# A change to a kernel

A Trainium2 kernel in raw Bass. Each change is traced through the code before it is run; then its result is given, and at the end why.

## The inputs

From the reference program:

~~~python
D_MODEL = 1024
BATCH = 1
SEQ = 2048
DEPTH = 2
DEC_BATCH = 8
DEC_SEQ = 1
PAST_LEN = 8192
PAGE_SIZE = 128
MIX_WIDTH = D_MODEL
A_HEADS = 8
A_HEAD_DIM = MIX_WIDTH // 2 // A_HEADS
A_WIDTH = A_HEADS * A_HEAD_DIM
Q_BLOCK = 128
B_GROUPS = 8
B_WIDTH = MIX_WIDTH - A_WIDTH
B_GROUP_DIM = B_WIDTH // B_GROUPS
B_CHUNK = 128
C_HEADS = 4
C_WIDTH = MIX_WIDTH
C_HEAD_DIM = C_WIDTH // C_HEADS
C_CHUNK = 128
CONV_W = 4
N_ATTN_LAYERS = (DEPTH + 1) // 2
N_MLSTM_LAYERS = DEPTH // 2
EVEN_COLS = 4 * A_WIDTH + A_HEADS + 3 * B_WIDTH
ODD_COLS = 3 * C_WIDTH + 2 * C_HEADS
EPS = 1e-6
kernel_name = "fox_gmlp_mlstm_hybrid_step"
F32 = jnp.float32
~~~

The reference program's inputs, by name, type and shape:

~~~text
x_prompt: float32 [1, 2048, 1024]
x_sample: float32 [8, 1, 1024]
cache_k: float32 [1, 640, 128, 8, 64]
cache_v: float32 [1, 640, 128, 8, 64]
cache_logf: float32 [1, 640, 128, 8]
state_c: float32 [1, 8, 4, 256, 256]
state_n: float32 [1, 8, 4, 256]
state_m: float32 [1, 8, 4]
state_conv: float32 [1, 8, 3, 1024]
page_table: int32 [8, 64]
norm_g: float32 [2, 1024]
final_g: float32 [1024]
even_w_in: float32 [1, 1024, 3592]
even_b_f: float32 [1, 8]
gmlp_ln_g: float32 [1, 512]
gmlp_ln_b: float32 [1, 512]
gmlp_w_s: float32 [1, 8, 128, 128]
gmlp_b_s: float32 [1, 8, 128]
even_w_out: float32 [1, 1024, 1024]
odd_w_in: float32 [1, 1024, 3080]
odd_b_i: float32 [1, 4]
odd_b_f: float32 [1, 4]
conv_w: float32 [1, 4, 1024]
conv_b: float32 [1, 1024]
mlstm_w_q: float32 [1, 4, 256, 256]
mlstm_w_k: float32 [1, 4, 256, 256]
mlstm_w_v: float32 [1, 4, 256, 256]
mlstm_norm_g: float32 [1, 1024]
mlstm_skip: float32 [1, 1024]
odd_w_out: float32 [1, 1024, 1024]
~~~

## The kernel

This version passes the check below. Parts that the changes do not touch are left out, as marked.

~~~python
import concourse.bass as bass
from concourse import mybir
from contextlib import ExitStack
F32 = mybir.dt.float32
BF16 = mybir.dt.bfloat16
I32 = mybir.dt.int32
ALU = mybir.AluOpType
ACT = mybir.ActivationFunctionType
AX = mybir.AxisListType
P = 128
D = 1024
KC = D // P
SEQ = 2048
NT = SEQ // P
NB = 8
PAGES = 64
N_PHYS = 640
AH, AD = 8, 64
AW = AH * AD
BW = 512
BG = 8
# ... lines 22 to 26 left out
NEG = -1e30
# ... lines 28 to 30 left out
def wait_stage(eng, stage, tile, back=0, per_tile=1, nth=None):
    nth = per_tile if nth is None else nth
    eng.wait_ge(stage, (tile + (LEAD - back)) * per_tile + nth)
def wait_dma(eng, stage, tile, back=0, dmas=1):
# ... lines 35 to 37 left out
        self.sem, self.names = sem, names
# ... lines 39 to 42 left out
class Scope:
# ... lines 44 to 51 left out
    def sb(self, name, shape, dt=F32):
        return self.stack.enter_context(self.nc.sbuf_tensor(f"{self.tag}_{name}", shape, dt))
    def ps(self, name, shape=(P, 512), dt=F32):
        return self.stack.enter_context(self.nc.psum_tensor(f"{self.tag}_{name}", list(shape), dt))
    def sem(self, name):
        self.taken.append(self.nc.alloc_semaphore(name=f"{self.tag}_{name}"))
        return self.taken[-1]
    def sems(self, names):
        return {n: self.sem(n) for n in names.split()}
def even_project(nc, io, keep):
    with ExitStack() as stack:
# ... lines 63 to 86 left out
        pages = s.sb("pages", [1, NB * PAGES], I32)
# ... lines 88 to 97 left out
        with ExitStack() as st2:
# ... lines 99 to 101 left out
            const = s2.sem("const")
# ... lines 103 to 125 left out
            def _(pool):
# ... lines 127 to 148 left out
                nc.gpsimd.affine_select(out=w_s_in[:], in_=w_s_in[:], compare_op=ALU.is_ge, fill=0.0, base=0,
                                        pattern=[[0, BG], [-1, P]], channel_multiplier=1).then_inc(step.sem, 1)
# ... lines 151 to 228 left out
                    op = nc.tensor.transpose(TR[g // 4][:, (g % 4) * P:(g % 4 + 1) * P], w_s_in[:, g, :], keep["ident"][:])
# ... lines 230 to 232 left out
                    op = nc.tensor.transpose(TR[0][:, k * NB:(k + 1) * NB], xs[:, k * P:(k + 1) * P], keep["ident"][0:NB, 0:NB])
# ... lines 234 to 243 left out
        with ExitStack() as st2:
# ... lines 245 to 254 left out
            GROUPS = 16
# ... lines 256 to 263 left out
            def _(sp):
# ... lines 265 to 271 left out
                def body(t, pair, r, last):
# ... lines 273 to 279 left out
                    for g in range(GROUPS):
                        wait_stage(sp, fr[g % 4], t, per_tile=USES, nth=g // 4)
                        for j in range(2):
                            page = sp.value_load(pages[0:1, bass.ds(t * 32 + (2 * g + j), 1)], min_val=0, max_val=N_PHYS - 1)
# ... lines 284 to 350 left out
            def _(dve):
# ... lines 352 to 365 left out
                def body(t, pair, r, last):
# ... lines 367 to 373 left out
                    def total(g):
# ... lines 375 to 377 left out
                        first = r * 32 + 2 * g
                        dst = keep["scores"][:, bass.ds(pair, 1), :, first:first + 2].rearrange("p a h g -> p (a g) h")
# ... lines 380 to 429 left out
            def _(pe):
                for n in ("turned", "p_vb", "p_u", "p_zb", "p_za", "p_q", "p_k", "p_v", "p_fg", "p_mix"):
                    pe.sem_inc(st[n], LEAD)
                def turn(t, slot):
                    wait_stage(pe, st["xn"], t)
                    wait_stage(pe, st["xT"], t, back=1)
                    for k in range(KC):
                        op = nc.tensor.transpose(TR[k // 4][:, (k % 4) * P:(k % 4 + 1) * P], x_in[slot][:, k * P:(k + 1) * P], keep["ident"][:])
                    op.then_inc(st["turned"], 1)
# ... lines 439 to 466 left out
def decode_softmax(nc, io, keep):
    HG = AH * PAGES
    with ExitStack() as st:
        s = Scope(nc, st, "dm")
        rows = s.sb("rows", [P, 4, D])
# ... lines 472 to 483 left out
        total = s.sb("total", [P, NB * AH])
        B = [s.ps(f"B{i}") for i in range(8)]
        loads = s.sems("idx rows")
# ... lines 487 to 493 left out
        scores = keep["scores"]
# ... lines 495 to 531 left out
        def _(act):
# ... lines 533 to 541 left out
            for i in range(4):
                for h in range(2):
                    dst = lf[:, 2 * i:2 * i + 2, 256 * h:256 * h + 256].rearrange("p b (h g) -> p h b g", h=4)
                    op = nc.scalar.activation(dst, B[2 * i + h][:].rearrange("p (h b g) -> p h b g", h=4, b=2), ACT.Copy)
            op.then_inc(step.sem, 1)
            step.wait(act, "negc")
            nc.scalar.activation(keep["negc"][:].rearrange("p t h -> p h t"), B[0][:, 0:P].rearrange("p (h t) -> p h t", t=NT), ACT.Copy, scale=-1.0).then_inc(step.sem, 1)
            step.wait(act, "exps")
            nc.scalar.activation(flat, flat, ACT.Exp).then_inc(step.sem, 1)
        @block.vector
        def _(dve):
# ... lines 553 to 562 left out
            nc.vector.tensor_copy(total[:], l4[:, :, PAGES - 1:PAGES].rearrange("p n g -> p (n g)")).then_inc(step.sem, 1)
# ... lines 564 to 570 left out
            step.wait(dve, "bias")
# ... lines 572 to 580 left out
            nc.vector.tensor_scalar(diag[:], keep["ident"][0:NB * AH, 0:NB * AH], mx1[:], None, ALU.mult).then_inc(step.sem, 1)
            step.wait(dve, "minus")
            nc.vector.tensor_tensor(flat, flat, B[2][:, 0:NB * AH].unsqueeze(2).to_broadcast([P, NB * AH, PAGES + 1]), ALU.subtract).then_inc(step.sem, 1)
# ... lines 584 to 586 left out
            nc.vector.reciprocal(total[:], B[3][:, 0:NB * AH]).then_inc(step.sem, 1)
            step.wait(dve, "norm")
            nc.vector.tensor_tensor(flat, flat, total[:].unsqueeze(2).to_broadcast([P, NB * AH, PAGES + 1]), ALU.mult).then_inc(step.sem, 1)
        @block.tensor
        def _(pe):
            pe.wait_ge(loads["rows"], 64)
            step.wait(pe, "turn")
            for i in range(4):
                for h in range(AH):
                    op = nc.tensor.transpose(B[2 * i + h // 4][:, (h % 4) * P:(h % 4 + 1) * P], rows[:, i, h:D:AH], keep["ident"][:])
# ... lines 597 to 599 left out
                nc.tensor.matmul(B[b][:], keep["after"][:], lf[:, b, :], start=True, stop=False)
                op = nc.tensor.matmul(B[b][:], keep["ones"][:], later[:, b, :], start=False, stop=True)
# ... lines 602 to 604 left out
            nc.tensor.matmul(B[0][:, 0:P], keep["ones"][:], pincl[:], start=False, stop=True).then_inc(step.sem, 1)
            step.wait(pe, "turn_max")
            nc.tensor.transpose(B[1][0:NB * AH, 0:P], mx[:], keep["ident"][:]).then_inc(step.sem, 1)
            step.wait(pe, "spread")
            nc.tensor.matmul(B[2][:, 0:NB * AH], keep["ones"][0:NB * AH, :], diag[:], start=True, stop=True).then_inc(step.sem, 1)
            step.wait(pe, "spread_sums")
            nc.tensor.matmul(B[3][:, 0:NB * AH], keep["ones"][:], mx[:], start=True, stop=True).then_inc(step.sem, 1)
def attend(nc, io, keep):
    with ExitStack() as st:
        s = Scope(nc, st, "at")
        w_out, w_in = keep["w_out"], keep["w_out_in"]
        HP = AH // 2
        GR = SEQ // 512
        UN = GR * HP
        KT = s.sb("KT", [P, HP, SEQ])
        QT = [s.sb(f"QT{i}", [P, 512]) for i in range(3)]
# ... lines 621 to 630 stand in the diff
        cT = s.sb("cT", [P, SEQ], BF16)
        cpc = PT[0][:].rearrange("p a n -> p (a n)").bitcast(BF16).rearrange("p (t c) -> p t c", c=P)
        pc = s.sb("pc", [P, 4, P], BF16)
        sel = s.sb("sel", [P, HP, P], BF16)
        ones_bf = s.sb("ones_bf", [P, P], BF16)
        m_qk = s.sb("m_qk", [P, 2, P], BF16)
        m_kq = s.sb("m_kq", [P, 2, P], BF16)
        cres = s.sb("cres", [P, NT, 2, HP])
        mpart = s.sb("mpart", [P, 4, 2, GR])
        nm = s.sb("nm", [P, 4, 2])
# ... lines 641 to 652 stand in the diff
        lowered, limited = s.sem("lowered"), s.sem("limited")
# ... lines 654 to 662 stand in the diff
        for u in range(UN):
            first.append(first[-1] + count(u))
        STEPS = first[UN]
        TAIL = 8
        unit_of = [u for u in range(UN) for _ in range(count(u))]
        def slot1(n):
            u = unit_of[n]
            qi, b = divmod(n - first[u], u // HP + 1)
            return u, qi, b, 512 if b < u // HP else (qi + 1) * P
        def slot2(i):
            u = unit_of[i]
            j = i - first[u]
            lo = P * max(0, j - 4 * (u // HP))
            return u, j, lo, 512 - lo
        p1_end = []
# ... lines 678 to 682 left out
        y_at = [range(0) for _ in range(STEPS + TAIL)]
        for g in range(GR - 1):
            start, room = first[4 * (g + 1)] + 3, 2 * count(4 * (g + 1)) - 3
            for k in range(8):
                i = start + k * room // 8
                y_at[i] = range(8 * g + k, 8 * g + k + 1)
        for k in range(TAIL):
            y_at[STEPS + k] = range(8 * (GR - 1) + k, 8 * (GR - 1) + k + 1)
        turns = [("k", t, 0) for t in range(4)] + [("c", g, 0) for g in range(GR)] + [("q", u, 0) for u in range(2)] + [("m", 0, 0)]
        t_end = [len(turns)]
# ... lines 693 to 709 stand in the diff
                u, j = slot2(i)[:2]
                g, hp = u // HP, u % HP
                events = [("q", u + 2, 0)] if u + 2 < UN else []
                if hp == 0:
                    events = [("x", 4 * g + t, 0) for t in range(4)] + events
                elif hp < 3 and g + 1 < GR:
                    events = [("k", 4 * g + 2 + 2 * hp + t, 0) for t in range(2)] + events
# ... lines 717 to 736 stand in the diff
        loads = [e for e, (kind, _, _) in enumerate(turns) if kind in "kqx"]
        load_no = {e: n for n, e in enumerate(loads)}
        def y_bank(y):
            k = y - 8 * (GR - 1)
            return (Y[:], S1[:, 0, :], S1[:, 1, :], S2[:, 0, :])[k % 4 if k > 0 else 0]
        main = st.enter_context(ExitStack())
        block = main.enter_context(nc.Block())
# ... lines 744 to 784 stand in the diff
            nc.gpsimd.memset(pc[:], 0.0).then_inc(c_const, 1)
# ... lines 786 to 793 stand in the diff
                    nc.gpsimd.affine_select(out=m_qk[rows, half, :], in_=m_qk[rows, half, :], compare_op=ALU.is_ge, fill=NEG,
                                            base=-64 * half, pattern=[[1, P]], channel_multiplier=-1).then_inc(const, 1)
                    nc.gpsimd.affine_select(out=m_kq[rows, half, :], in_=m_kq[rows, half, :], compare_op=ALU.is_ge, fill=NEG,
                                            base=64 * half, pattern=[[-1, P]], channel_multiplier=1).then_inc(const, 1)
                    n += 2
                for hp in range(HP):
                    nc.gpsimd.affine_select(out=sel[rows, hp, :], in_=ones_bf[rows, :], compare_op=ALU.is_ge, fill=0.0,
                                            base=-3 * hp, pattern=[[0, P]], channel_multiplier=1).then_inc(const, 1)
                    n += 1
            pool.wait_ge(const, n)
            for hh in range(2):
                rows = slice(64 * hh, 64 * hh + 64)
# ... lines 806 to 822 stand in the diff
        def _(act):
            def evacuate(e):
                kind, a, half = turns[e]
# ... lines 826 to 831 stand in the diff
                    nc.scalar.activation(QT[a % 3][:], T[:], ACT.Copy).then_inc(evac, 1)
                elif kind == "c":
                    nc.scalar.activation(cT[:, 512 * a:512 * a + 512], T[:], ACT.Copy).then_inc(evac, 1)
                else:
                    at = slice((a % 4) * P, (a % 4 + 1) * P)
                    if kind == "x" and a // 4 >= 2 - half:
                        act.wait_ge(projected, 8 * (a // 4 - 1 + half))
                    if kind == "k":
                        dst = KT[:, :, a * P:(a + 1) * P]
                    else:
                        dst = yB[:, :, at] if half else yA[(a // 4) % 2][:, :, at]
                    nc.scalar.activation(dst, T[:].rearrange("p (k n) -> p k n", k=4), ACT.Copy).then_inc(evac, 1)
# ... lines 844 to 860 stand in the diff
        def _(dve):
# ... lines 862 to 867 stand in the diff
            nc.vector.tensor_tensor(cres[:], by_pair(keep["negc"][:]), c_piece(0), ALU.subtract).then_inc(c_split, 1)
            dve.wait_ge(c_split, 2)
            nc.vector.tensor_copy(c_piece(1), cres[:]).then_inc(c_split, 1)
            dve.wait_ge(c_split, 3)
            nc.vector.tensor_tensor(cres[:], cres[:], c_piece(1), ALU.subtract).then_inc(c_split, 1)
            dve.wait_ge(c_split, 4)
            nc.vector.tensor_copy(c_piece(2), cres[:]).then_inc(c_split, 1)
            def maximum(n):
                u, qi, b, width = slot1(n)
                dve.wait_ge(q_scored, 2 * (n + 1))
                if n == first[u] and u:
                    dve.wait_ge(lowered, u)
                nc.vector.tensor_reduce(mpart[:, qi, :, b], S1[:, :, 0:width], AX.X, ALU.max).then_inc(maxed, 1)
                if n + 1 == first[u + 1]:
                    limit(u)
            def limit(u):
                g = u // HP
                dve.wait_ge(maxed, first[u + 1])
# ... lines 886 to 889 left out
                if u:
                    dve.wait_ge(turned, m_turn[u - 1] + 1)
# ... lines 892 to 896 left out
                dve.wait_ge(limited, 5 * u + 3)
                nc.vector.tensor_tensor(nm[:], nm[:], m_piece(1), ALU.subtract).then_inc(limited, 1)
                dve.wait_ge(limited, 5 * u + 4)
                nc.vector.tensor_copy(m_piece(2), nm[:]).then_inc(limited, 1)
            def gate(u):
# ... lines 902 to 929 stand in the diff
                nc.vector.tensor_tensor(xh[y % 2][:], xh[y % 2][:], y_bank(y), ALU.add).then_inc(h_ready, 1)
# ... lines 931 to 948 stand in the diff
        def _(pe):
            halves = (slice(0, 64), slice(64, 128))
            def turn(e):
                kind, a, half = turns[e]
# ... lines 953 to 962 stand in the diff
                        op = nc.tensor.matmul(T[:, t * P:(t + 1) * P], pc[:, t, :], keep["ident_bf"][:], start=True, stop=True)
                elif kind == "c":
                    pe.wait_ge(c_split, 5)
                    for t in range(4):
# ... lines 967 to 975 stand in the diff
                g, hp = u // HP, u % HP
# ... lines 977 to 983 stand in the diff
                    nc.tensor.matmul(S1[:, hh, 0:width], QT[u % 3][rows, qi * P:(qi + 1) * P], KT[rows, hp, 512 * b:512 * b + width],
                                     start=True, stop=False, skip_group_check=True)
                for hh, rows in enumerate(halves):
                    op = nc.tensor.matmul(S1[:, hh, 0:width], sel[rows, hp, :], cT[rows, 512 * b:512 * b + width],
                                          start=False, stop=True, skip_group_check=True)
# ... lines 989 to 997 left out
            def score_keys(i):
                u, j, lo, n = slot2(i)
                g, hp = u // HP, u % HP
                if i:
                    pe.wait_ge(exped, 2 * i)
# ... lines 1003 to 1005 left out
                if j >= 4 * g:
                    for half in range(2):
                        for hh, rows in enumerate(halves):
                            nc.tensor.matmul(S2[:, hh, 64 * half:64 * half + 64], m_kq[rows, half, :],
                                             keep["ident_bf"][rows, 64 * hh:64 * hh + 64], start=False, stop=False, skip_group_check=True)
                if j == 0:
                    pe.wait_ge(evac, m_turn[u] + 1)
                for hh, rows in enumerate(halves):
                    nc.tensor.matmul(S2[:, hh, 0:n], ones_bf[rows, :], mT[u % 2][rows, lo:512],
                                     start=False, stop=True, skip_group_check=True).then_inc(k_scored, 1)
            def product(i):
# ... lines 1017 to 1033 stand in the diff
                if y == 0:
                    pe.wait_ge(w_in, 16 * KC)
                if y % 8 == 0:
                    pe.wait_ge(gated, HP * (g + 1))
                    pe.wait_ge(evac, x_turn[4 * g + 3, 1] + 1)
                    if g == GR - 1:
                        pe.wait_ge(exped, 2 * STEPS)
                        pe.wait_ge(maxed, STEPS)
                need = y if y <= 8 * (GR - 1) else max(8 * (GR - 1) + 1, y - 3)
                if need:
                    pe.wait_ge(h_ready, need)
# ... lines 1045 to 1047 left out
            for e in range(t_end[0] - 1):
                turn(e)
            for n in range(first[1]):
                score_queries(n)
            turn(t_end[0] - 1)
            for i in range(STEPS):
                score_keys(i)
# ... lines 1055 to 1077 stand in the diff
                turn(e)
        main.close()
        with ExitStack() as st2:
            s2 = Scope(nc, st2, "as")
            step = Chain(s2.sem("step"), "order turn self_v add_v gate turn_y yT project residual".split())
            load, stored = s2.sem("load"), s2.sem("stored")
            attT = rc[:, 0:4 * NB].rearrange("p (c b) -> p c b", b=NB)
            rows, xs, vs, own = yA[0][0:NB, 0:2, :].rearrange("p a n -> p (a n)"), yA[1][0:NB, 0:2, :].rearrange("p a n -> p (a n)"), stage[0][0:NB, :], stage[1][0:NB, :]
# ... lines 1086 to 1089 left out
            def _(sp):
                sp.dma_start(rows, io["s_mixed"]).then_inc(load, 16)
# ... lines 1092 to 1097 left out
            def _(act):
                step.wait(act, "yT")
                nc.scalar.activation(sT, Y[:, 0:KC * NB].rearrange("p (k b) -> p k b", b=NB), ACT.Copy).then_inc(step.sem, 1)
            @block.vector
            def _(dve):
# ... lines 1103 to 1105 left out
                nc.vector.tensor_tensor(v3(own), v3(vs), keep["s_self"][:].unsqueeze(2).to_broadcast([NB, AH, AD]), ALU.mult).then_inc(step.sem, 1)
                step.wait(dve, "add_v")
                nc.vector.tensor_tensor(own, own, T[0:NB, :], ALU.add).then_inc(step.sem, 1)
                step.wait(dve, "gate")
                nc.vector.scalar_tensor_tensor(rows[:, 0:AW], own, 0.5, rows[:, 0:AW], ALU.mult, ALU.mult).then_inc(step.sem, 1)
# ... lines 1111 to 1113 left out
            def _(pe):
                step.wait(pe, "turn")
                for c in range(4):
                    op = nc.tensor.transpose(T[0:NB, c * P:(c + 1) * P], attT[:, c, :], keep["ident"][:])
# ... lines 1118 to 1120 left out
                    op = nc.tensor.transpose(Y[:, k * NB:(k + 1) * NB], rows[:, k * P:(k + 1) * P], keep["ident"][0:NB, 0:NB])
# ... lines 1122 to 1127 left out
def mlstm(nc, io, keep):
    with ExitStack() as st:
# ... lines 1130 to 1142 left out
        with ExitStack() as st2:
# ... lines 1144 to 1170 left out
            loads, const = s2.sem("loads"), s2.sem("const")
# ... lines 1172 to 1184 left out
            half = lambda t_: t_.rearrange("p (h e d) -> p h e d", h=2, e=2)
# ... lines 1186 to 1227 left out
            def _(pool):
# ... lines 1229 to 1237 left out
                nc.gpsimd.affine_select(out=sel[:], in_=sel[:], compare_op=ALU.not_equal, fill=1.0, base=0,
                                        pattern=[[-1, CH], [0, P]], channel_multiplier=1).then_inc(const, 1)
                pool.wait_ge(loads, 16 * 10)
                nc.gpsimd.tensor_tensor(ngh[:], ngh[:], keep["half"][:].to_broadcast([P, D]), ALU.mult).then_inc(const, 1)
                nc.gpsimd.tensor_tensor(skiph[:], skiph[:], keep["half"][:].to_broadcast([P, D]), ALU.mult).then_inc(const, 1)
# ... lines 1243 to 1466 left out
            def _(pe):
# ... lines 1468 to 1473 left out
                                op = nc.tensor.transpose(B[4 * j + h][:, (2 * e + c) * P:(2 * e + c + 1) * P], src[:, h, c, e * P:(e + 1) * P], keep["ident"][:])
# ... lines 1475 to 1482 left out
                def turn(t):
                    wait_stage(pe, q["xn"], t)
                    wait_stage(pe, q["a_v"], t, back=1)
                    for k in range(KC):
                        op = nc.tensor.transpose(B[4 + k // 4][:, (k % 4) * P:(k % 4 + 1) * P], x[:, k * P:(k + 1) * P], keep["ident"][:])
                    op.then_inc(q["p_xT"], 1)
# ... lines 1489 to 1515 left out
                    nc.tensor.matmul(B[2][:, 12:16], keep["ones"][:], lf[:], start=True, stop=True)
                    nc.tensor.matmul(B[2][0:CH, 16:17], lf[:], keep["ones"][:, 0:1], start=True, stop=True).then_inc(q["p_cum"], 1)
# ... lines 1518 to 1522 left out
                    nc.tensor.transpose(B[2][0:CH, 32:32 + P], gg[:], keep["ident"][:]).then_inc(q["p_gT"], 1)
# ... lines 1524 to 1533 left out
                    nc.tensor.transpose(B[2][:, 20:24], M[:], keep["ident"][0:CH, 0:CH]).then_inc(q["p_M"], 1)
# ... lines 1535 to 1544 left out
                        op = nc.tensor.transpose(B[k // 4][:, (k % 4) * P:(k % 4 + 1) * P], cv[:, k, :], keep["ident"][:])
# ... lines 1546 to 1632 left out
                sp.wait_ge(step.sem, step.names.index("turn") + 1)
# ... lines 1634 to 1835 left out
                nc.tensor.matmul(B[7][:, 0:NB * CH], keep["ones"][0:NB, :], ad[:].rearrange("p b h -> p (b h)"), start=True, stop=True).then_inc(step.sem, 1)
# ... lines 1837 to 1864 left out
        T = [s.ps(f"T{i}") for i in range(4)]
        O = [s.ps(f"O{i}") for i in range(4)]
        loads = s.sem("loads")
# ... lines 1868 to 1953 left out
            def turn(t, pair, r, n=P):
                pe.wait_ge(ld[f"y{r}"], (pair + (LEAD + 1)) * 16)
                wait_stage(pe, q["yT"], t, back=2)
                for k in range(KC):
                    op = nc.tensor.transpose(T[2 * r + k // 4][:, (k % 4) * n:(k % 4 + 1) * n], y[r][0:n, k * P:(k + 1) * P], keep["ident"][0:n, 0:n])
                op.then_inc(q["turned"], 1)
# ... lines 1960 to 1974 left out
    io = {
        "x_prompt": ins["x_prompt"].rearrange("a s d -> (a s) d"),
        "x_sample": ins["x_sample"].rearrange("b a d -> (b a) d"),
        "cache_k": ins["cache_k"].rearrange("l n p h d -> (l n p) (h d)"),
        "cache_v": ins["cache_v"].rearrange("l n p h d -> (l n p) (h d)"),
        "cache_logf": ins["cache_logf"].rearrange("l n p h -> (l n) (p h)"),
# ... lines 1981 to 2017 left out
        keep = {
            "ident": g.sb("ident", [P, P]), "ones": g.sb("ones", [P, P]),
            "upto": g.sb("upto", [P, P]), "after": g.sb("after", [P, P]),
            "mask_bf": g.sb("mask_bf", [P, P], BF16), "maskT_bf": g.sb("maskT_bf", [P, P], BF16),
            "ident_bf": g.sb("ident_bf", [P, P], BF16), "minus_half": g.sb("minus_half", [P, 1]),
            "half": g.sb("half", [P, 1]),
# ... lines 2024 to 2027 left out
            keep["scores"] = Scope(nc, layer0, "g0").sb("scores", [P, NB, AH, PAGES + 1])
# ... lines 2029 to 2060 left out
~~~

## The check

Each version is built for the chip and then run in the instruction-level simulator with its race detector on. The run must end, and the outputs must be finite and agree with the reference within bounds. A version can fail by a data race, a semaphore race, a deadlock, NaN or inf, wrong values, a read of memory that it has not written, or a refusal by the build. The simulator fills memory that was never written with NaN and refuses most reads of bytes that still belong to an earlier tile.

## Change 1, to the kernel above

~~~diff
--- before.py
+++ after.py
@@ -621,10 +621,14 @@
         V = s.sb("V", [P, NT, AW])
         yA = [s.sb(f"yA{i}", [P, HP, 512]) for i in range(2)]
         yB = s.sb("yB", [P, KC - HP, 512])
-        PT = [s.sb(f"PT{i}", [P, 2, 512]) for i in range(3)]
-        stage = [s.sb(f"stage{i}", [P, AW]) for i in range(4)]
+        PT = [s.sb(f"PT{i}", [P, 2, 512]) for i in range(2)]
+        psum = s.sb("psum", [P, 2, 512])
+        stage = [s.sb(f"stage{i}", [P, AW]) for i in range(3)]
         xh = [s.sb(f"xh{i}", [P, 512]) for i in range(2)]
-        vpage = [s.sb(f"vpage{i}", [P, 2, AW]) for i in range(4)]
+        vpage = [s.sb(f"vpage{i}", [P, 2, AW]) for i in range(2)]
+        spage = [s.sb(f"spage{i}", [P, 2, AW]) for i in range(3)]
+        strip_sum = s.sb("strip_sum", [P, AW])
+        own_head = s.sb("own_head", [P, AH])
         acc = s.sb("acc", [P, 2, AW])
         rc = s.sb("rc", [P, 512])
         mT = [s.sb(f"mT{i}", [P, 512], BF16) for i in range(2)]
@@ -641,12 +645,13 @@
         pages = s.sb("pages", [NB, PAGES], I32)
         S1 = s.ps("S1", (P, 2, 512))
         S2 = s.ps("S2", (P, 2, 512))
-        O, Z, Y, T = (s.ps(n) for n in "OZYT")
+        O, D, Y, T = (s.ps(n) for n in "ODYT")
         const, c_const = s.sem("const"), s.sem("c_const")
         pages_in = s.sem("pages_in")
-        staged = [s.sem(f"staged{i}") for i in range(4)]
+        staged = [s.sem(f"staged{i}") for i in range(3)]
         v_in = [s.sem(f"v_in{i}") for i in range(GR)]
-        vp_in = [s.sem(f"vp_in{i}") for i in range(4)]
+        vp_in = [s.sem(f"vp_in{i}") for i in range(2)]
+        sp_in = [s.sem(f"sp_in{i}") for i in range(3)]
         x_got = [s.sem(f"x_got{i}") for i in range(2)]
         x_put = [s.sem(f"x_put{i}") for i in range(2)]
         q_scored, maxed = s.sem("q_scored"), s.sem("maxed")
@@ -654,9 +659,9 @@
         c_split = s.sem("c_split")
         k_scored, exped, used = s.sem("k_scored"), s.sem("exped"), s.sem("used")
         turned, evac = s.sem("turned"), s.sem("evac")
-        o_free, gated = s.sem("o_free"), s.sem("gated")
+        o_free, inverted, gated, summed = s.sem("o_free"), s.sem("inverted"), s.sem("gated"), s.sem("summed")
         projected, h_ready = s.sem("projected"), s.sem("h_ready")
-        weighed, added = s.sem("weighed"), s.sem("added")
+        weighed, added, paged, masked = s.sem("weighed"), s.sem("added"), s.sem("paged"), s.sem("masked")
         def count(u):
             return 4 * (u // HP + 1)
         first = [0]
@@ -693,17 +698,35 @@
         def pe_us(i):
             if i >= STEPS:
                 return 7.2
-            n = slot2(i)[3]
             p1 = p1_end[i] - (p1_end[i - 1] if i else first[1])
-            return (n * 2.1 + n * 3.4) / 1000 + 0.3 + 1.2 * p1 + 7.1 * len(y_at[i])
-        spare = [max(0.0, pe_us(i) - (1.2 * (p1_end[i] - (p1_end[i - 1] if i else first[1])) if i < STEPS else 0) - 0.7 * len(y_at[i]))
-                 for i in range(STEPS + TAIL)]
-        total, so_far, pair_end = sum(spare[:-1]), 0.0, []
-        PAIRS = NB * PAGES // 2
+            return slot2(i)[3] * 3.9 / 1000 + 0.3 + 1.2 * p1 + 7.1 * len(y_at[i])
+        PAIRS = NB * PAGES // 4
+        GROUPS = PAIRS // 2
+        SEQ_P, SEQ_G = PAIRS // NB, GROUPS // NB
+        whole = sum(pe_us(i) for i in range(STEPS + TAIL - 3))
+        so_far, d_end, s_end = 0.0, [], []
+        closed = [STEPS + TAIL] * NB
+        nd = ns = nb = 0
         for i in range(STEPS + TAIL):
-            so_far += spare[i]
-            pair_end.append(min(PAIRS, round(PAIRS * so_far / total)))
-        done_seq = 0
+            so_far += pe_us(i)
+            ready = sum(i > c for c in closed)
+            while nd < min(PAIRS, round(PAIRS * so_far / whole)) and nd <= SEQ_P * (ready + 1):
+                nd += 1
+            while ns < min(GROUPS, int(GROUPS * so_far / whole)) and ns < SEQ_G * (ready + 1):
+                ns += 1
+            d_end.append(nd)
+            s_end.append(ns)
+            if nb < NB and nd >= SEQ_P * (nb + 1) and i and s_end[i - 1] >= SEQ_G * (nb + 1):
+                closed[nb] = i
+                nb += 1
+        assert nd == PAIRS and ns == GROUPS and nb == NB and max(closed) < STEPS + TAIL
+        def in_step(ends, i):
+            return range(ends[i - 1] if i else 0, ends[i])
+        loads_at = [[] for _ in range(STEPS + TAIL)]
+        for i in range(STEPS + TAIL):
+            loads_at[i] += [("v", d + 2) for d in in_step(d_end, i) if d + 2 < PAIRS]
+            loads_at[i] += [("s", 2 * g + r) for g in in_step(s_end, i) for r in (3, 4) if 2 * g + r < 2 * GROUPS]
+        late = [[] for _ in range(STEPS + TAIL + 1)]
         for i in range(STEPS + TAIL):
             here = []
             if i < STEPS:
@@ -717,20 +740,22 @@
                 if hp >= 2:
                     events = events + [("x", 4 * g + 2 * hp - 4 + t, 1) for t in range(2)]
                 here += events[j * len(events) // count(u):(j + 1) * len(events) // count(u)]
-            while done_seq < NB and i >= 2 and pair_end[i - 2] >= 32 * (done_seq + 1):
-                here.append(("d", done_seq, 0))
-                done_seq += 1
+            here += [("d", b, 0) for b in range(NB) if closed[b] + 1 == i]
             turns += here
             t_end.append(len(turns))
+            if i == STEPS or i and i < STEPS and i == first[unit_of[i]]:
+                late[i] = [len(turns)]
+                turns.append(("z", (unit_of[i] if i < STEPS else UN) - 1, 0))
+                t_end[-1] = len(turns)
             if i < STEPS and i + 1 == first[unit_of[i] + 1] and unit_of[i] + 1 < UN:
+                late[i].append(len(turns))
                 turns.append(("m", unit_of[i] + 1, 0))
                 t_end[-1] = len(turns)
-        while done_seq < NB:
-            turns.append(("d", done_seq, 0))
-            done_seq += 1
+        turns += [("d", b, 0) for b in range(NB) if closed[b] + 1 == STEPS + TAIL]
         TE = len(turns)
         d_turn = {a: e for e, (kind, a, _) in enumerate(turns) if kind == "d"}
         m_turn = {a: e for e, (kind, a, _) in enumerate(turns) if kind == "m"}
+        z_turn = {a: e for e, (kind, a, _) in enumerate(turns) if kind == "z"}
         x_turn = {(a, h): e for e, (kind, a, h) in enumerate(turns) if kind == "x"}
         q_turn = {a: e for e, (kind, a, _) in enumerate(turns) if kind == "q"}
         k_turn = {a: e for e, (kind, a, _) in enumerate(turns) if kind == "k"}
@@ -744,41 +769,32 @@
         @block.sync
         def _(sp):
             sp.dma_start(pages[:], io["page_table"]).then_inc(pages_in, 16)
-            def stage_in(n):
-                kind, t, half = turns[loads[n]]
-                if n >= 4:
-                    sp.wait_ge(turned, loads[n - 4] + 1)
-                if kind == "q":
-                    g, hp = t // HP, t % HP
-                    sp.dma_start(stage[n % 4][:].rearrange("p (t c) -> p t c", t=4),
-                                 io["q_prompt"][512 * g:512 * g + 512, P * hp:P * hp + P].rearrange("(t p) c -> p t c", p=P)).then_inc(staged[n % 4], 16)
-                else:
-                    source = {"k": io["k_prompt"], "x": io["mix_scratch"][:, AW * half:AW * half + AW]}[kind]
-                    sp.dma_start(stage[n % 4][:], source[t * P:(t + 1) * P, :]).then_inc(staged[n % 4], 16)
-            def values_in(g):
-                sp.dma_start(V[:, 4 * g:4 * g + 4, :], io["v_prompt"][512 * g:512 * g + 512, :].rearrange("(t p) c -> p t c", p=P)).then_inc(v_in[g], 16)
-            def page_pair(k):
-                if k >= 4:
-                    sp.wait_ge(added, k - 3)
-                if k >= 4 and k % 32 == 3:
-                    sp.wait_ge(turned, d_turn[k // 32 - 1] + 1)
+            sp.wait_ge(pages_in, 16)
+            def page(k, dst, sem):
+                at = sp.value_load(pages[k // PAGES:k // PAGES + 1, k % PAGES:k % PAGES + 1], min_val=0, max_val=N_PHYS - 1)
+                sp.dma_start(dst, io["cache_v"][bass.ds(at * P, P), :]).then_inc(sem, 16)
+            def weighed_pair(d):
+                if d >= 2:
+                    sp.wait_ge(added, d - 1)
+                    if (d - 2) % SEQ_P == SEQ_P - 1:
+                        sp.wait_ge(turned, d_turn[(d - 2) // SEQ_P] + 1)
                 for j in range(2):
-                    page = sp.value_load(pages[k // 32:k // 32 + 1, 2 * (k % 32) + j:2 * (k % 32) + j + 1], min_val=0, max_val=N_PHYS - 1)
-                    sp.dma_start(vpage[k % 4][:, j, :], io["cache_v"][bass.ds(page * P, P), :]).then_inc(vp_in[k % 4], 16)
-            got = 0
-            while got < len(loads) and loads[got] < t_end[0]:
-                stage_in(got)
-                got += 1
-            values_in(0)
-            sp.wait_ge(pages_in, 16)
+                    page(4 * d + j, vpage[d % 2][:, j, :], vp_in[d % 2])
+            def strip_pair(n):
+                if n >= 3:
+                    sp.wait_ge(paged, 4 * ((n - 3) // 2 + 1))
+                for j in range(2):
+                    page(4 * n + 2 + j, spage[n % 3][:, j, :], sp_in[n % 3])
+            for n in range(2):
+                weighed_pair(n)
+            for n in range(3):
+                strip_pair(n)
             for i in range(STEPS + TAIL):
-                while got < len(loads) and loads[got] < t_end[min(i + 3, STEPS + TAIL)]:
-                    stage_in(got)
-                    got += 1
-                if i % 8 == 0 and 1 <= i // 8 < GR:
-                    values_in(i // 8)
-                for k in range(min(PAIRS, (pair_end[i - 1] if i else 0) + 4 * (i > 0)), min(PAIRS, pair_end[i] + 4)):
-                    page_pair(k)
+                for kind, n in loads_at[i]:
+                    if kind == "v":
+                        weighed_pair(n)
+                    else:
+                        strip_pair(n)
         @block.gpsimd
         def _(pool):
             nc.gpsimd.memset(cpc, 0.0).then_inc(c_const, 1)
@@ -786,8 +802,15 @@
             nc.gpsimd.memset(ones_bf[:], 1.0).then_inc(const, 1)
             nc.gpsimd.memset(m_qk[:], 0.0).then_inc(const, 1)
             nc.gpsimd.memset(m_kq[:], 0.0).then_inc(const, 1)
-            pool.wait_ge(const, 3)
-            n = 3
+            nc.gpsimd.memset(own_head[:], 0.0).then_inc(const, 1)
+            pool.wait_ge(const, 4)
+            n = 4
+            for strip in range(4):
+                rows = slice(32 * strip, 32 * strip + 32)
+                nc.gpsimd.affine_select(out=own_head[rows, :], in_=own_head[rows, :], compare_op=ALU.not_equal, fill=1.0,
+                                        base=0, pattern=[[-1, AH]], channel_multiplier=1).then_inc(const, 1)
+                n += 1
+            pool.wait_ge(const, n)
             for hh in range(2):
                 rows = slice(64 * hh, 64 * hh + 64)
                 for half in range(2):
@@ -806,17 +829,43 @@
                 for hp in range(HP):
                     nc.gpsimd.affine_select(out=sel[rows, hp, :], in_=sel[rows, hp, :], compare_op=ALU.is_ge, fill=0.0,
                                             base=3 * hp + 2, pattern=[[0, P]], channel_multiplier=-1).then_inc(const, 1)
+            def stage_in(n):
+                kind, t, half = turns[loads[n]]
+                if n >= 3:
+                    pool.wait_ge(turned, loads[n - 3] + 1)
+                if kind == "q":
+                    g, hp = t // HP, t % HP
+                    pool.dma_start(stage[n % 3][:].rearrange("p (t c) -> p t c", t=4),
+                                   io["q_prompt"][512 * g:512 * g + 512, P * hp:P * hp + P].rearrange("(t p) c -> p t c", p=P)).then_inc(staged[n % 3], 16)
+                else:
+                    source = {"k": io["k_prompt"], "x": io["mix_scratch"][:, AW * half:AW * half + AW]}[kind]
+                    pool.dma_start(stage[n % 3][:], source[t * P:(t + 1) * P, :]).then_inc(staged[n % 3], 16)
+            def values_in(g):
+                pool.dma_start(V[:, 4 * g:4 * g + 4, :], io["v_prompt"][512 * g:512 * g + 512, :].rearrange("(t p) c -> p t c", p=P)).then_inc(v_in[g], 16)
             def residual_in(y):
                 if y >= 2:
                     pool.wait_ge(x_put[y % 2], 16 * (y // 2))
                 pool.dma_start(xh[y % 2][:], io["x_prompt"][(y // 2) * P:(y // 2 + 1) * P, 512 * (y % 2):512 * (y % 2) + 512]).then_inc(x_got[y % 2], 16)
+            def residual_out(y):
+                pool.wait_ge(h_ready, y + 1)
+                pool.dma_start(io["h1"][(y // 2) * P:(y // 2 + 1) * P, 512 * (y % 2):512 * (y % 2) + 512], xh[y % 2][:]).then_inc(x_put[y % 2], 16)
+            got = 0
+            while got < len(loads) and loads[got] < t_end[0]:
+                stage_in(got)
+                got += 1
+            values_in(0)
             residual_in(0)
             residual_in(1)
-            for y in range(2 * NT):
-                pool.wait_ge(h_ready, y + 1)
-                pool.dma_start(io["h1"][(y // 2) * P:(y // 2 + 1) * P, 512 * (y % 2):512 * (y % 2) + 512], xh[y % 2][:]).then_inc(x_put[y % 2], 16)
-                if y + 2 < 2 * NT:
-                    residual_in(y + 2)
+            for i in range(STEPS + TAIL):
+                while got < len(loads) and loads[got] < t_end[min(i + 2, STEPS + TAIL)]:
+                    stage_in(got)
+                    got += 1
+                if i % 8 == 0 and 1 <= i // 8 < GR:
+                    values_in(i // 8)
+                for y in y_at[i]:
+                    residual_out(y)
+                    if y + 2 < 2 * NT:
+                        residual_in(y + 2)
             for r in range(2):
                 pool.wait_ge(x_put[r], 16 * NT)
         @block.scalar
@@ -826,6 +875,12 @@
                 act.wait_ge(turned, e + 1)
                 if kind == "d":
                     nc.scalar.activation(keep["s_dec"][:, 4 * a:4 * a + 4], T[:, 0:4], ACT.Copy).then_inc(evac, 1)
+                elif kind == "z":
+                    if a:
+                        act.wait_ge(gated, a)
+                    nc.scalar.activation(rc[:], T[:], ACT.Ln).then_inc(evac, 1)
+                    act.wait_ge(evac, e + 1)
+                    nc.scalar.activation(rc[:], rc[:], ACT.Exp, scale=-1.0).then_inc(inverted, 1)
                 elif kind == "m":
                     nc.scalar.activation(mT[a % 2][:], T[:], ACT.Copy).then_inc(evac, 1)
                 elif kind == "q":
@@ -844,17 +899,25 @@
             def exp(i):
                 u, j, lo, n = slot2(i)
                 act.wait_ge(k_scored, 2 * (i + 1))
-                if i >= 3:
-                    act.wait_ge(used, 2 * (i - 2))
+                if i >= 2:
+                    act.wait_ge(used, 2 * (i - 1))
+                    act.wait_ge(summed, i - 1)
                 for hh in range(2):
                     h = 2 * (u % HP) + hh
-                    nc.scalar.activation(PT[i % 3][:, hh, 0:n], S2[:, hh, 0:n], ACT.Exp, bias=keep["negc"][:, j, h:h + 1]).then_inc(exped, 1)
+                    nc.scalar.activation(PT[i % 2][:, hh, 0:n], S2[:, hh, 0:n], ACT.Exp, bias=keep["negc"][:, j, h:h + 1]).then_inc(exped, 1)
             for e in range(t_end[0]):
                 evacuate(e)
+            held = []
             for i in range(STEPS):
                 exp(i)
+                for e in held:
+                    evacuate(e)
+                held = late[i] if turns[t_end[i + 1] - 1][0] == "z" else []
                 for e in range(t_end[i], t_end[i + 1]):
-                    evacuate(e)
+                    if e not in held:
+                        evacuate(e)
+            for e in held:
+                evacuate(e)
             for e in range(t_end[STEPS], TE):
                 evacuate(e)
         @block.vector
@@ -862,6 +925,7 @@
             by_pair = lambda ap: ap.rearrange("p t (b a) -> p t a b", a=2)
             c_piece = lambda n: cpc.rearrange("p t (a c) -> p t a c", a=2)[:, :, :, n:3 * HP:3]
             m_piece = lambda n: pc[:].rearrange("p t (a c) -> p t a c", a=2)[:, :, :, n]
+            nc.vector.memset(D[:], 0.0).then_inc(masked, 1)
             dve.wait_ge(c_const, 2)
             nc.vector.tensor_copy(c_piece(0), by_pair(keep["negc"][:])).then_inc(c_split, 1)
             dve.wait_ge(c_split, 1)
@@ -902,28 +966,46 @@
                 g, hp = u // HP, u % HP
                 rows = yA[g % 2][:, hp, :]
                 dve.wait_ge(used, 2 * first[u + 1])
-                if u:
-                    dve.wait_ge(gated, u)
-                nc.vector.reciprocal(rc[:], Z[:]).then_inc(o_free, 1)
                 dve.wait_ge(evac, x_turn[4 * g + 3, 0] + 1)
                 nc.vector.scalar_tensor_tensor(rows, O[:], 0.5, rows, ALU.mult, ALU.mult).then_inc(o_free, 1)
-                dve.wait_ge(o_free, 2 * (u + 1))
+            def normalise(u):
+                rows = yA[(u // HP) % 2][:, u % HP, :]
+                dve.wait_ge(o_free, u + 1)
+                dve.wait_ge(inverted, u + 1)
                 nc.vector.tensor_tensor(rows, rows, rc[:], ALU.mult).then_inc(gated, 1)
-            def page_pair(k):
-                b = k // 32
-                w = keep["scores"][:, b, :, 2 * (k % 32):2 * (k % 32) + 2].rearrange("p h j -> p j h").unsqueeze(3).to_broadcast([P, 2, AH, AD])
+            def add_up(i):
+                u, j, lo, n = slot2(i)
+                dve.wait_ge(exped, 2 * (i + 1))
+                if j == 0:
+                    if u:
+                        dve.wait_ge(turned, z_turn[u - 1] + 1)
+                    nc.vector.tensor_copy(psum[:], PT[i % 2][:]).then_inc(summed, 1)
+                else:
+                    dve.wait_ge(summed, i)
+                    nc.vector.tensor_tensor(psum[:, :, lo:512], psum[:, :, lo:512], PT[i % 2][:, :, 0:n], ALU.add).then_inc(summed, 1)
+            def page_pair(d):
+                b, p = d // SEQ_P, 4 * (d % SEQ_P)
+                w = keep["scores"][:, b, :, p:p + 2].rearrange("p h j -> p j h").unsqueeze(3).to_broadcast([P, 2, AH, AD])
                 split = lambda ap: ap.rearrange("p j (h d) -> p j h d", h=AH)
-                here = vpage[k % 4][:]
-                dve.wait_ge(vp_in[k % 4], 32 * (k // 4 + 1))
-                if k % 32 == 0:
+                here = vpage[d % 2][:]
+                dve.wait_ge(vp_in[d % 2], 32 * (d // 2 + 1))
+                if d % SEQ_P == 0:
                     if b:
-                        dve.wait_ge(added, k)
+                        dve.wait_ge(added, d)
                     nc.vector.tensor_tensor(split(acc[:]), split(here), w, ALU.mult).then_inc(added, 1)
                 else:
                     nc.vector.tensor_tensor(split(here), split(here), w, ALU.mult).then_inc(weighed, 1)
-                    dve.wait_ge(weighed, k - b)
-                    dve.wait_ge(added, k)
-                    nc.vector.tensor_tensor(here if k % 32 == 31 else acc[:], acc[:], here, ALU.add).then_inc(added, 1)
+                    dve.wait_ge(weighed, d - b)
+                    dve.wait_ge(added, d)
+                    nc.vector.tensor_tensor(here if d % SEQ_P == SEQ_P - 1 else acc[:], acc[:], here, ALU.add).then_inc(added, 1)
+            def pick_heads(b):
+                dve.wait_ge(paged, 4 * SEQ_G * (b + 1))
+                if b == 0:
+                    dve.wait_ge(const, 4 + 4 + 8 + 16)
+                else:
+                    dve.wait_ge(turned, d_turn[b - 1] + 1)
+                nc.vector.tensor_tensor(strip_sum[:].rearrange("p (h d) -> p h d", h=AH), D[:].rearrange("p (h d) -> p h d", h=AH),
+                                        own_head[:].unsqueeze(2).to_broadcast([P, AH, AD]), ALU.mult).then_inc(masked, 1)
             def residual(y):
                 dve.wait_ge(projected, y + 1)
                 dve.wait_ge(x_got[y % 2], 16 * (y // 2 + 1))
@@ -931,18 +1013,22 @@
             for n in range(first[1]):
                 maximum(n)
             for i in range(STEPS + TAIL):
-                if i < STEPS:
-                    todo = list(range(p1_end[i - 1] if i else first[1], p1_end[i]))
-                    for n in todo[:1]:
-                        maximum(n)
-                    if i and i == first[unit_of[i]]:
-                        gate(unit_of[i] - 1)
-                    for n in todo[1:]:
-                        maximum(n)
-                elif i == STEPS:
-                    gate(UN - 1)
-                for k in range(pair_end[i - 1] if i else 0, pair_end[i]):
-                    page_pair(k)
+                todo = list(range(p1_end[i - 1] if i else first[1], p1_end[i])) if i < STEPS else []
+                for n in todo[:1]:
+                    maximum(n)
+                if 1 <= i <= STEPS:
+                    add_up(i - 1)
+                if i > 1 and i - 1 <= STEPS and (i - 1 == STEPS or i - 1 == first[unit_of[i - 1]]):
+                    normalise((unit_of[i - 1] if i - 1 < STEPS else UN) - 1)
+                for d in in_step(d_end, i):
+                    page_pair(d)
+                for b in range(NB):
+                    if closed[b] == i:
+                        pick_heads(b)
+                if i == STEPS or i and i < STEPS and i == first[unit_of[i]]:
+                    gate((unit_of[i] if i < STEPS else UN) - 1)
+                for n in todo[1:]:
+                    maximum(n)
                 for y in y_at[i]:
                     residual(y)
         @block.tensor
@@ -953,10 +1039,17 @@
                 if e:
                     pe.wait_ge(evac, e)
                 if kind == "d":
-                    pe.wait_ge(added, 32 * (a + 1))
+                    pe.wait_ge(added, SEQ_P * (a + 1))
+                    pe.wait_ge(masked, a + 2)
                     for c in range(4):
+                        cols = slice(c * P, (c + 1) * P)
                         for j in range(2):
-                            op = nc.tensor.matmul(T[:, c:c + 1], vpage[(32 * a + 31) % 4][:, j, c * P:(c + 1) * P], keep["ones"][:, 0:1], start=j == 0, stop=j == 1, skip_group_check=True)
+                            nc.tensor.matmul(T[:, c:c + 1], vpage[(SEQ_P * a + SEQ_P - 1) % 2][:, j, cols], keep["ones"][:, 0:1], start=j == 0, stop=False, skip_group_check=True)
+                        op = nc.tensor.matmul(T[:, c:c + 1], strip_sum[:, cols], keep["ones"][:, 0:1], start=False, stop=True, skip_group_check=True)
+                elif kind == "z":
+                    pe.wait_ge(summed, first[a + 1])
+                    for hh, rows in enumerate(halves):
+                        op = nc.tensor.matmul(T[rows, :], keep["ones"][:, 0:AD], psum[:, hh, :], start=True, stop=True, skip_group_check=True)
                 elif kind == "m":
                     pe.wait_ge(limited, 5 * (a + 1))
                     for t in range(4):
@@ -967,9 +1060,9 @@
                         op = nc.tensor.matmul(T[:, t * P:(t + 1) * P], cpc[:, 4 * a + t, :], keep["ident_bf"][:], start=True, stop=True)
                 else:
                     n = load_no[e]
-                    pe.wait_ge(staged[n % 4], 16 * (n // 4 + 1))
+                    pe.wait_ge(staged[n % 3], 16 * (n // 3 + 1))
                     for c in range(4):
-                        op = nc.tensor.transpose(T[:, c * P:(c + 1) * P], stage[n % 4][:, c * P:(c + 1) * P], keep["ident"][:])
+                        op = nc.tensor.transpose(T[:, c * P:(c + 1) * P], stage[n % 3][:, c * P:(c + 1) * P], keep["ident"][:])
                 op.then_inc(turned, 1)
             def score_queries(n):
                 u, qi, b, width = slot1(n)
@@ -977,7 +1070,7 @@
                 if n == first[u]:
                     pe.wait_ge(evac, max(q_turn[u], k_turn[4 * g + 3]) + 1)
                 if n == 0:
-                    pe.wait_ge(const, 3 + 8 + 16)
+                    pe.wait_ge(const, 4 + 4 + 8 + 16)
                 if n:
                     pe.wait_ge(maxed, n)
                 for hh, rows in enumerate(halves):
@@ -1017,17 +1110,28 @@
                 u, j, lo, n = slot2(i)
                 hp = u % HP
                 if j == 0 and u:
-                    pe.wait_ge(o_free, 2 * u)
+                    pe.wait_ge(o_free, u)
                 if j % 4 == 0 and u % HP == 0:
                     pe.wait_ge(v_in[j // 4], 16)
                 pe.wait_ge(exped, 2 * (i + 1))
                 last = j == count(u) - 1
                 for hh, rows in enumerate(halves):
                     h = 2 * hp + hh
-                    nc.tensor.matmul(O[rows, lo:512], V[:, j, h * AD:(h + 1) * AD], PT[i % 3][:, hh, 0:n], start=j == 0, stop=last, skip_group_check=True)
-                for hh, rows in enumerate(halves):
-                    nc.tensor.matmul(Z[rows, lo:512], keep["ones"][:, 0:AD], PT[i % 3][:, hh, 0:n], start=j == 0, stop=last,
+                    nc.tensor.matmul(O[rows, lo:512], V[:, j, h * AD:(h + 1) * AD], PT[i % 2][:, hh, 0:n], start=j == 0, stop=last,
                                      skip_group_check=True).then_inc(used, 1)
+            def strips(g):
+                b = g // SEQ_G
+                if g % SEQ_G == 0:
+                    pe.wait_ge(masked, b + 1)
+                for r in range(2):
+                    n = 2 * g + r
+                    pe.wait_ge(sp_in[n % 3], 32 * (n // 3 + 1))
+                for strip in range(4):
+                    n, j = 2 * g + strip // 2, strip % 2
+                    p = (4 * n + 2 + j) % PAGES
+                    op = nc.tensor.matmul(D[32 * strip:32 * strip + AH, :], keep["scores"][:, b, :, p], spage[n % 3][:, j, :],
+                                          start=g % SEQ_G == 0, stop=g % SEQ_G == SEQ_G - 1, skip_group_check=True)
+                    op.then_inc(paged, 1)
             def project(y):
                 t, m = y // 2, y % 2
                 g = t // 4
@@ -1055,23 +1159,25 @@
                 todo = list(range(p1_end[i - 1] if i else first[1], p1_end[i]))
                 for n in todo[:1]:
                     score_queries(n)
-                here = list(range(t_end[i], t_end[i + 1]))
-                for e in here:
-                    if turns[e][0] != "m":
+                for e in range(t_end[i], t_end[i + 1]):
+                    if e not in late[i]:
                         turn(e)
                 for y in y_at[i]:
                     project(y)
+                for g in in_step(s_end, i):
+                    strips(g)
                 if i:
                     product(i - 1)
                 for n in todo[1:]:
                     score_queries(n)
-                for e in here:
-                    if turns[e][0] == "m":
-                        turn(e)
+                for e in late[i]:
+                    turn(e)
             product(STEPS - 1)
             for i in range(STEPS, STEPS + TAIL):
                 for e in range(t_end[i], t_end[i + 1]):
                     turn(e)
+                for g in in_step(s_end, i):
+                    strips(g)
                 for y in y_at[i]:
                     project(y)
             for e in range(t_end[STEPS + TAIL], TE):
~~~

### Trace

1. Hunks, in order.
 - Buffers: `PT` 3 to 2, new `psum`, `stage` 4 to 3, `vpage` 4 to 2, new `spage` x3, `strip_sum`, `own_head`. PSUM `Z` is renamed `D`. Semaphores `sp_in`, `inverted`, `summed`, `paged`, `masked` are added.
 - Planning: `PAIRS`=128, `GROUPS`=64, `SEQ_P`=16, `SEQ_G`=8, with `d_end`, `s_end`, `closed`, `loads_at`, `late`, and turns of kind "z".
 - SP now issues page loads only. Pool takes `stage_in` and `values_in` beside the residuals, and builds `own_head`.
 - ACT: "z" evacuation by Ln then Exp(-1), `exp` on two slots, `held`.
 - DVE: memset of `D`, `gate` split from `normalise`, `add_up`, `page_pair`, `pick_heads`, new loop order.
 - PE: "d" and "z" turns, `product` without Z, `strips`, `late`.

2. Space. `PT` plus `psum` is unchanged. `stage` is -2 KiB, `vpage` -8, `spage` +12, `strip_sum` +2, `own_head` +32 B, so growth is about 4 KiB. The total cannot be formed from the printed lines. PSUM is S1 2 + S2 2 + O, D, Y, T = 8 banks, which fits.

3. Page coverage. Pair d takes pages 4d and 4d+1. Pair n of strips takes 4n+2 and 4n+3, n=0..127. Together they cover 512 pages. Group g=7 uses n=14,15, pages 58, 59, 62, 63, with b=0. Correct.

4. Is D read where it was never written? Matmuls write only 8 rows of each quadrant. `nc.vector.memset(D[:], 0.0)` fills the rest, and `own_head` is zero there. PE waits `masked` >= b+1, and `pick_heads(b)` waits `paged` >= 32(b+1), so bank D never has both engines at once. The Trainium skill's PSUM page says `first_mm` clears bits per bank and quadrant, so the four strips accumulate independently. The four strips have separate quadrants; closed.

5. `strip_sum` reuse: `pick_heads(b)` waits `d_turn[b-1] + 1`, and the "d" turn waits `masked` >= a+2, meaning the memset plus picks 0..a. Matched.

6. Page slots. Pair 15 lands in slot 1, and `vpage[(16a+15) % 2]` reads slot 1. `weighed` at d=1 is 1, at d=17 (b=1) is 16, both exact. Strip pair 3 waits `paged` 4 (group 0), and pair 5 waits 8 (group 1, which read slot 2). Each wait names the last reader.

7. Can SP block itself? `weighed_pair(17)` waits for the "d" turn of sequence 0, while group 7 needs strip pair 15, loaded with group 6. Within one step "v" loads precede "s" loads, so it would block only if group 6 and pair 15 fall in the same step. Group 6 needs 128f >= 14 and pair 15 needs 15.5. `whole` is about 271.6+48+187.2+170.4+36 = 713 us, so the gap is about 8.4 us. Only a step with a projection (about 10.6 us) can span it. With an even `p1_end`, around step 20 the sum goes 69.9 to 80.5 (thresholds 78.0 and 86.4), and around step 56 it goes 252.5 to 263.1 (256.3 and 264.7). Neither spans. The `p1_end` lines are left out, so this stays likely rather than proved.

8. PT on two slots: `exp(i)` waits `used` 2(i-1) and `summed` i-1, which are both readers of step i-2. `cpc` lies in `PT[0]`; the "c" turns are all evacuated before `exp(0)`. Closed.

9. `psum`: j=0 has lo=0, n=512, so the copy fills it. The next unit's copy waits `z_turn[u-1] + 1`. The "z" turn waits `summed` >= first[a+1], which `add_up(first[a+1]-1)` supplies at that same DVE step. Each row half of T gets its head's sum, and Ln then Exp(-x) gives the reciprocal.

10. `held`, middle trip, unit 0 to 1 (i=4). PE runs `product(3)`, then "z". ACT runs `exp(4)`, its other turns, `exp(5)`, then evacuates "z". `exp(5)` needs `score_keys(5)`, which PE issues before the next turn, plus `used` 8 and `summed` 4, both already supplied. DVE reaches `normalise(0)` in step 5 after `add_up(4)`. No cycle. Overwriting `rc` waits `gated` a, which follows its last reader.

11. Does each projection find its rows normalised? For y=0: start is first[4]+3 = 19. `normalise(3)` runs in DVE step 17, since first[4]=16 and i-1=16. `gated` reaches 4 before DVE gets to `residual(0)` in step 19. Likewise y=8 is at step 51 against `normalise(7)` at 49, and y=16 at 99 against 97.

12. The last block. STEPS = 4*(4+8+12+16) = 160. `y_at[STEPS + k]` gives y=24 at step 160. PE in `project(24)` has g=3 and y%8==0, so it executes `pe.wait_ge(gated, HP * (g + 1))`, that is `gated` >= 16. Only `normalise` increments `gated`, once per unit, so 16 needs `normalise(15)`.

13. When does DVE run `normalise(15)`? The condition is `i - 1 == STEPS or i - 1 == first[unit_of[i - 1]]`. At i=160, i-1=159 and first[15]=144, so neither part holds. At i=161 the first part holds. `normalise(15)` therefore stands in step 161.

14. What does DVE do in step 160? `add_up(159)`, the page pairs, any `pick_heads`, `gate(15)` (which increments `o_free`, no longer `gated`), then `for y in y_at[i]: residual(y)` with y=24. `residual(24)` starts with `dve.wait_ge(projected, 25)`. Projections 0..23 account for 24, as the per-y waits in the passing loop show, so the 25th must come from `project(24)`.

15. Could anything release it? PE is in order and stands at `gated` >= 16 with 15 reached. DVE stands at `projected` >= 25 and cannot reach step 161. ACT can still finish the "z" evacuation and raise `inverted` to 16, but that wait is not the one blocking. Pool stops in `residual_out(24)` on `h_ready` 25. Formerly `gate(UN - 1)` at i == STEPS raised `gated` itself before `residual(24)`; the split moved that increment behind it.

16. Remaining places. Pool `stage_in` waits only on earlier turns, and three slots match `n % 3`. The const total 4+4+8+16 = 32 agrees with the added memset and four selects.

17. Weighing: the cycle in 12 to 15 depends on no timing and no left-out plan line, since PE and DVE wait on each other at step 160 in every schedule. No race or uninitialised read showed up before it. Forecast: the run stops with PE waiting for `gated` 16 and DVE for `projected` 25.

Verdict before the run: it deadlocks (chance of passing: 4 in 100).

### Result

The version deadlocked.

~~~text
DeadlockException: Deadlock detected!
simulate(): machine quiescent with 6 timeline(s) still parked — deadlock:
  Core 0: DVE waits for PE, PE waits for DVE.
  The program has branches, so an instruction said to be still to come may never run.
  Core 0: DVE is stuck at I-16180 (EventSemaphore, just before kernel.py:1012): at_projected (Sem134) is 24 and must be >= 25. PE I-20164 (Matmult, kernel.py:1150) would add 1, but comes 9 instructions after I-20155, where PE is stuck; 7 more instructions would add to it.
  Core 0: PE is stuck at I-20155 (EventSemaphore, just before kernel.py:1150): at_gated (Sem132) is 15 and must be >= 16. DVE I-16184 (TensorTensor, kernel.py:975) would add 1, but comes 3 instructions after I-16180, where DVE is stuck.
  Core 0: ACT is stuck at I-14345 (Activation, kernel.py:877): at_turned (Sem128) is 107 and must be >= 108. PE I-20242 (Matmult, kernel.py:1048) would add 1, but comes 77 instructions after I-20155, where PE is stuck.
  Core 0: SP is stuck at I-12749 (TensorLoad, kernel.py:774): at_added (Sem137) is 123 and must be >= 124. DVE I-16189 (TensorTensor, kernel.py:1000) would add 1, but comes 6 instructions after I-16180, where DVE is stuck; 4 more instructions would add to it.
  Core 0: PL is stuck at I-13236 (DMACopy, kernel.py:851): at_h_ready (Sem135) is 24 and must be >= 25. DVE I-16181 (TensorTensor, kernel.py:1012) would add 1, but comes 1 instruction after I-16180, where DVE is stuck; 7 more instructions would add to it.
~~~

## Trying a fix

Steps 12 to 15 found it: DVE stands before `residual(24)` with `at_projected` 24 of 25, PE in `project(24)` with `at_gated` 15 of 16. The repair must put `normalise(15)` behind `gate(15)` and ahead of that residual, in DVE step 160.

~~~diff
--- before.py
+++ after.py
@@ -1019,6 +1019,6 @@
                 if 1 <= i <= STEPS:
                     add_up(i - 1)
-                if i > 1 and i - 1 <= STEPS and (i - 1 == STEPS or i - 1 == first[unit_of[i - 1]]):
-                    normalise((unit_of[i - 1] if i - 1 < STEPS else UN) - 1)
+                if 1 < i <= STEPS and i - 1 == first[unit_of[i - 1]]:
+                    normalise(unit_of[i - 1] - 1)
                 for d in in_step(d_end, i):
                     page_pair(d)
@@ -1028,4 +1028,6 @@
                 if i == STEPS or i and i < STEPS and i == first[unit_of[i]]:
                     gate((unit_of[i] if i < STEPS else UN) - 1)
+                if i == STEPS:
+                    normalise(UN - 1)
                 for n in todo[1:]:
                     maximum(n)
~~~

In step 160 `normalise(15)` waits for `inverted` 16. The last "z" turn needs only `summed` 160 and earlier turns, and PE issues it before `project(24)`; ACT needs `gated` 15, already reached. So `gated` reaches 16 before `residual(24)`, still one increment per unit. No space is added. The tail steps after 160 and the final values have not run yet, so a hidden second fault there is the remaining risk; the counts for the last pages and picks look consistent. Chance of passing: 86 in 100.

The patched version passed the check.

The run confirms that the last unit's product completes in time and that the tail after step 160 runs through with values within bounds; the patched version was not run on a chip. The patch cures the fault. It gives up the split's one-step gap for unit 15 alone: DVE waits for `inverted` 16 right after `gate(15)`. Units 0 to 14 keep it. Neither hunk was run without the other.

## Why change 1 failed

The deciding rule comes from the code: an increment in an in-order stream cannot stand behind a wait that another engine can satisfy only after that increment. The Trainium skill's page on debugging hangs names unsatisfiable semaphore waits as a cause, so a chip would hang too (not run).

The trace in hindsight. The forecast before the change's run was right, and steps 12 to 15 decided it.

Step 7 called its result likely rather than proved, because the `p1_end` lines are left out. The first run settles that doubt: SP got as far as waiting for `added` 124, which is pair 125. The last pair that waits for a "d" turn is 113. The patched version then ran to the end.

To carry over. When one routine is split and its semaphore increment moves to a later loop step, run the final trips by hand. Check that no wait earlier in the same in-order stream depends, through another engine, on that moved increment.
